# Differential attention: moving the combination of the two softmax maps from the vector engine to GpSimd

A Trainium2 kernel in raw Bass, reviewed for correctness before it was run.

## The reference

~~~python
import math
import jax
import jax.numpy as jnp
from jax import lax
import numpy as np
D_MODEL = 1024
BATCH = 1
SEQ = 1024
DEPTH = 2
GRID_W = 64
CTX_LEN = 256
ROPE_BASE = 10000.0
A_HEADS = 4
A_DQK = D_MODEL // (8 * A_HEADS)
A_DV = 2 * A_DQK
A_WIDTH = A_HEADS * A_DV
A_QK = A_HEADS * 2 * A_DQK
Q_BLOCK = 128
B_HEADS = 4
B_DK = D_MODEL // (4 * B_HEADS)
B_DV = D_MODEL // (4 * B_HEADS)
B_WIDTH = B_HEADS * B_DV
B_QK = B_HEADS * B_DK
RET_CHUNK = 128
RET_LOG_GAMMA = tuple(math.log(1.0 - 2.0 ** (-5 - h)) for h in range(B_HEADS))
C_GROUPS = 4
C_WIDTH = D_MODEL // 4
C_GW = C_WIDTH // C_GROUPS
POOL_WINDOWS = (2, 4, 8, 16)
D_WIDTH = D_MODEL // 4
CONV_K = 31
MIX_WIDTH = A_WIDTH + B_WIDTH + C_WIDTH + D_WIDTH
D_FF = ((8 * D_MODEL + 3 * 256 - 1) // (3 * 256)) * 256
COL_SIZES = (A_QK, A_WIDTH, B_QK, B_WIDTH, A_QK, B_QK, B_WIDTH, B_WIDTH, C_WIDTH, 2 * D_WIDTH)
CTX_COLS = A_QK + A_WIDTH + B_QK + B_WIDTH
IN_COLS = sum(COL_SIZES)
kernel_name = 'hybrid_diffusion_parallel_groups'
def _rms_norm(x, g, eps=1e-6):
    xf = x.astype(jnp.float32)
    y = xf * lax.rsqrt(jnp.mean(xf * xf, axis=-1, keepdims=True) + eps)
    return (y * g.astype(jnp.float32)).astype(x.dtype)
def _layer_norm(x, g, b, eps=1e-5):
    xf = x.astype(jnp.float32)
    mu = jnp.mean(xf, axis=-1, keepdims=True)
    var = jnp.mean(jnp.square(xf - mu), axis=-1, keepdims=True)
    y = (xf - mu) * lax.rsqrt(var + eps) * g.astype(jnp.float32) + b.astype(jnp.float32)
    return y.astype(x.dtype)
def _modulate(h, shift, scale):
    return h * (1 + scale) + shift
def _split_cols(u):
    parts, start = [], 0
    for size in COL_SIZES:
        if start >= u.shape[-1]:
            break
        parts.append(u[..., start:start + size])
        start += size
    return parts
def _axial_rope(row, col, d, dtype):
    n_freq = d // 4
    inv = ROPE_BASE ** (-jnp.arange(n_freq, dtype=jnp.float32) / n_freq)
    ang = jnp.concatenate([row.astype(jnp.float32)[:, None] * inv,
                           col.astype(jnp.float32)[:, None] * inv], axis=-1)
    return jnp.cos(ang).astype(dtype), jnp.sin(ang).astype(dtype)
def _apply_rope(x, cos, sin):
    x1, x2 = jnp.split(x, 2, axis=-1)
    return jnp.concatenate([x1 * cos - x2 * sin, x1 * sin + x2 * cos], axis=-1)
def _heads_qk(u):
    b, t, _ = u.shape
    return u.reshape(b, t, A_HEADS, 2, A_DQK).transpose(0, 2, 3, 1, 4)
def _heads_v(u, n_heads):
    b, t, w = u.shape
    return u.reshape(b, t, n_heads, w // n_heads).transpose(0, 2, 1, 3)
def _diff_attend(q, k, v, lam):
    s = jnp.einsum('bhcqd,bhckd->bhcqk', q, k, preferred_element_type=jnp.float32) * (A_DQK ** -0.5)
    p = jax.nn.softmax(s, axis=-1)
    w = p[:, :, 0] - lam * p[:, :, 1]
    return jnp.einsum('bhqk,bhkd->bhqd', w.astype(v.dtype), v)
def _diff_attn_blocks(q, k_all, v_all, lam):
    b, h, _, t, d = q.shape
    nb = t // Q_BLOCK
    qb = q.reshape(b, h, 2, nb, Q_BLOCK, d).transpose(3, 0, 1, 2, 4, 5)
    out = lax.map(lambda qi: _diff_attend(qi, k_all, v_all, lam), qb)
    return out.transpose(1, 2, 0, 3, 4).reshape(b, h, t, A_DV)
def _diff_head_out(o, g, lam_init):
    b, h, t, dv = o.shape
    o = _rms_norm(o.transpose(0, 2, 1, 3), g, eps=1e-5) * (1.0 - lam_init)
    return o.reshape(b, t, h * dv)
def _chunk(x):
    b, h, t, d = x.shape
    return x.reshape(b, h, t // RET_CHUNK, RET_CHUNK, d)
def _ret_scan(kc, vc, s0):
    c = kc.shape[3]
    lg = jnp.asarray(RET_LOG_GAMMA, jnp.float32)
    j = jnp.arange(c, dtype=jnp.float32)
    w_end = jnp.exp(lg[:, None] * (c - 1.0 - j))
    kv = jnp.einsum('bhncd,hc,bhnce->nbhde', kc.astype(jnp.float32), w_end,
                    vc.astype(jnp.float32))
    chunk_decay = jnp.exp(lg * c)[None, :, None, None]
    def step(s, kv_n):
        return chunk_decay * s + kv_n, s
    s_fin, s_prev = lax.scan(step, s0, kv)
    return s_prev, s_fin
def _ret_out(qc, kc, vc, s_prev):
    c = qc.shape[3]
    lg = jnp.asarray(RET_LOG_GAMMA, jnp.float32)
    j = jnp.arange(c, dtype=jnp.float32)
    dist = j[:, None] - j[None, :]
    dmat = jnp.where(dist >= 0, jnp.exp(lg[:, None, None] * jnp.maximum(dist, 0.0)), 0.0)
    qf, kf, vf = qc.astype(jnp.float32), kc.astype(jnp.float32), vc.astype(jnp.float32)
    scores = jnp.einsum('bhncd,bhnmd->bhncm', qf, kf) * dmat[None, :, None]
    y = jnp.einsum('bhncm,bhnme->bhnce', scores, vf)
    cross_decay = jnp.exp(lg[:, None] * (j + 1.0))
    y = y + jnp.einsum('bhncd,nbhde->bhnce', qf, s_prev) * cross_decay[None, :, None, :, None]
    b, h, n, _, dv = y.shape
    return y.reshape(b, h, n * c, dv)
def _retention(q, k, v, s0):
    qc, kc, vc = _chunk(q), _chunk(k), _chunk(v)
    s_prev, s_fin = _ret_scan(kc, vc, s0)
    return _ret_out(qc, kc, vc, s_prev), s_fin
def _head_layer_norm(y, dtype, eps=1e-6):
    b, h, t, d = y.shape
    mu = jnp.mean(y, axis=-1, keepdims=True)
    var = jnp.mean(jnp.square(y - mu), axis=-1, keepdims=True)
    yn = (y - mu) * lax.rsqrt(var + eps)
    return yn.transpose(0, 2, 1, 3).reshape(b, t, h * d).astype(dtype)
def _pool_mixer(u, w_pool_l, s_pool_l):
    b, t, cw = u.shape
    uf = u.astype(jnp.float32)
    csum = jnp.concatenate([jnp.zeros((b, 1, cw), jnp.float32), jnp.cumsum(uf, axis=1)], axis=1)
    pos = jnp.arange(t)
    parts = []
    for g, w in enumerate(POOL_WINDOWS):
        lo = jnp.clip(pos - w // 2, 0, t)
        hi = jnp.clip(pos + w - w // 2, 0, t)
        cs = csum[..., g * C_GW:(g + 1) * C_GW]
        mean = (cs[:, hi] - cs[:, lo]) / (hi - lo).astype(jnp.float32)[None, :, None]
        parts.append(mean - uf[..., g * C_GW:(g + 1) * C_GW])
    d = jnp.stack(parts, axis=2)
    y = jnp.einsum('btgc,gce->btge', d, w_pool_l.astype(jnp.float32)).reshape(b, t, cw)
    return (y * s_pool_l.astype(jnp.float32)).astype(u.dtype)
def _conformer_conv(u, conv_w_l, conv_b_l, ln_g_l, ln_b_l, w_pw2_l):
    a, g = jnp.split(u, 2, axis=-1)
    h = a * jax.nn.sigmoid(g)
    h = lax.conv_general_dilated(h, conv_w_l, window_strides=(1,),
                                 padding=[(CONV_K // 2, CONV_K // 2)],
                                 dimension_numbers=('NWC', 'WIO', 'NWC'),
                                 feature_group_count=D_WIDTH) + conv_b_l
    h = _layer_norm(h, ln_g_l, ln_b_l)
    return jax.nn.silu(h) @ w_pw2_l
def _swiglu(h, wg, wu, wd):
    return (jax.nn.silu(h @ wg) * (h @ wu)) @ wd
def _mixing(u_lat, u_ctx, w_in_l, w_out_l, lam, lam_init, g_subln_l, w_pool_l, s_pool_l,
            conv_w_l, conv_b_l, conv_ln_g_l, conv_ln_b_l, w_conv_out_l, rope_a, rope_b, last):
    dtype = u_lat.dtype
    bsz = u_lat.shape[0]
    p_lat = u_lat @ w_in_l
    p_ctx = u_ctx @ (w_in_l[:, :CTX_COLS] if last else w_in_l)
    kA_l, vA_l, kB_l, vB_l, qA_l, qB_l, gF_l, gB_l, pool_l, glu_l = _split_cols(p_lat)
    pc = _split_cols(p_ctx)
    qA = _apply_rope(_heads_qk(qA_l), *rope_a)
    kA_ctx = _heads_qk(pc[0])
    vA_ctx = _heads_v(pc[1], A_HEADS)
    kA_all = jnp.concatenate([kA_ctx, _apply_rope(_heads_qk(kA_l), *rope_a)], axis=3)
    vA_all = jnp.concatenate([vA_ctx, _heads_v(vA_l, A_HEADS)], axis=2)
    yA_lat = _diff_head_out(_diff_attn_blocks(qA, kA_all, vA_all, lam), g_subln_l, lam_init)
    k_scale = B_DK ** -0.5
    qB = _apply_rope(_heads_v(qB_l, B_HEADS), *rope_b)
    kB = _apply_rope(_heads_v(kB_l, B_HEADS), *rope_b) * k_scale
    vB = _heads_v(vB_l, B_HEADS)
    kB_ctx = _heads_v(pc[2], B_HEADS) * k_scale
    vB_ctx = _heads_v(pc[3], B_HEADS)
    s0 = jnp.zeros((bsz, B_HEADS, B_DK, B_DV), jnp.float32)
    flip = lambda t: jnp.flip(t, axis=2)
    if last:
        s_cf = _ret_scan(_chunk(kB_ctx), _chunk(vB_ctx), s0)[1]
        s_cb = _ret_scan(_chunk(flip(kB_ctx)), _chunk(flip(vB_ctx)), s0)[1]
    else:
        qB_ctx = _heads_v(pc[5], B_HEADS)
        yf_c, s_cf = _retention(qB_ctx, kB_ctx, vB_ctx, s0)
        yb_c, s_cb = _retention(flip(qB_ctx), flip(kB_ctx), flip(vB_ctx), s0)
        yB_ctx = (jax.nn.silu(pc[6]) * _head_layer_norm(yf_c, dtype)
                  + jax.nn.silu(pc[7]) * _head_layer_norm(flip(yb_c), dtype))
    yf = _retention(qB, kB, vB, s_cf)[0]
    yb = flip(_retention(flip(qB), flip(kB), flip(vB), s_cb)[0])
    yB_lat = jax.nn.silu(gF_l) * _head_layer_norm(yf, dtype) + jax.nn.silu(gB_l) * _head_layer_norm(yb, dtype)
    yC_lat = _pool_mixer(pool_l, w_pool_l, s_pool_l)
    yD_lat = _conformer_conv(glu_l, conv_w_l, conv_b_l, conv_ln_g_l, conv_ln_b_l, w_conv_out_l)
    y_lat = jnp.concatenate([yA_lat, yB_lat, yC_lat, yD_lat], axis=-1) @ w_out_l
    if last:
        return y_lat, None
    yA_ctx = _diff_head_out(_diff_attend(_heads_qk(pc[4]), kA_ctx, vA_ctx, lam), g_subln_l, lam_init)
    yC_ctx = _pool_mixer(pc[8], w_pool_l, s_pool_l)
    yD_ctx = _conformer_conv(pc[9], conv_w_l, conv_b_l, conv_ln_g_l, conv_ln_b_l, w_conv_out_l)
    y_ctx = jnp.concatenate([yA_ctx, yB_ctx, yC_ctx, yD_ctx], axis=-1) @ w_out_l
    return y_lat, y_ctx
def setup_inputs(seed: int = 0) -> dict:
    key = jax.random.key(seed)
    ks = jax.random.split(key, 28)
    L, D = DEPTH, D_MODEL
    def nrm(k, shape, s):
        return jax.random.normal(k, shape, jnp.float32) * s
    def gain(k, shape):
        return 1.0 + 0.1 * jax.random.normal(k, shape, jnp.float32)
    return {
        'x': nrm(ks[0], (BATCH, SEQ, D), 1.0),
        'c': nrm(ks[1], (BATCH, D), 1.0),
        'ctx': nrm(ks[2], (BATCH, CTX_LEN, D), 1.0),
        'c_ctx': nrm(ks[3], (D,), 1.0),
        'w_ada': nrm(ks[4], (L, D, 6 * D), 0.5 * D ** -0.5),
        'b_ada': nrm(ks[5], (L, 6 * D), 0.02),
        'g_pre_mix': gain(ks[6], (L, D)),
        'g_post_mix': gain(ks[7], (L, D)),
        'g_pre_ffn': gain(ks[8], (L, D)),
        'g_post_ffn': gain(ks[9], (L, D)),
        'w_in': nrm(ks[10], (L, D, IN_COLS), D ** -0.5),
        'w_out': nrm(ks[11], (L, MIX_WIDTH, D), MIX_WIDTH ** -0.5),
        'lam_q1': nrm(ks[12], (L, A_DQK), 0.1),
        'lam_k1': nrm(ks[13], (L, A_DQK), 0.1),
        'lam_q2': nrm(ks[14], (L, A_DQK), 0.1),
        'lam_k2': nrm(ks[15], (L, A_DQK), 0.1),
        'g_subln': gain(ks[16], (L, A_DV)),
        'w_pool': nrm(ks[17], (L, C_GROUPS, C_GW, C_GW), C_GW ** -0.5),
        's_pool': 0.5 + 0.1 * jax.random.normal(ks[18], (L, C_WIDTH), jnp.float32),
        'conv_w': nrm(ks[19], (L, CONV_K, 1, D_WIDTH), CONV_K ** -0.5),
        'conv_b': nrm(ks[20], (L, D_WIDTH), 0.02),
        'conv_ln_g': gain(ks[21], (L, D_WIDTH)),
        'conv_ln_b': nrm(ks[22], (L, D_WIDTH), 0.02),
        'w_conv_out': nrm(ks[23], (L, D_WIDTH, D_WIDTH), D_WIDTH ** -0.5),
        'w_ffn_gate': nrm(ks[24], (L, D, D_FF), D ** -0.5),
        'w_ffn_up': nrm(ks[25], (L, D, D_FF), D ** -0.5),
        'w_ffn_down': nrm(ks[26], (L, D_FF, D), D_FF ** -0.5),
    }
def reference(x, c, ctx, c_ctx, w_ada, b_ada, g_pre_mix, g_post_mix, g_pre_ffn, g_post_ffn,
              w_in, w_out, lam_q1, lam_k1, lam_q2, lam_k2, g_subln, w_pool, s_pool,
              conv_w, conv_b, conv_ln_g, conv_ln_b, w_conv_out, w_ffn_gate, w_ffn_up, w_ffn_down):
    t_len = x.shape[1]
    ROWS = t_len // GRID_W
    row = jnp.repeat(jnp.arange(ROWS, dtype=jnp.int32), GRID_W)
    col = jnp.tile(jnp.arange(GRID_W, dtype=jnp.int32), ROWS)
    rope_a = _axial_rope(row, col, A_DQK, x.dtype)
    rope_b = _axial_rope(row, col, B_DK, x.dtype)
    sc = jax.nn.silu(c)
    scc = jax.nn.silu(c_ctx)
    h_lat, h_ctx = x, ctx
    for l in range(DEPTH):
        last = l == DEPTH - 1
        mod_lat = (sc @ w_ada[l] + b_ada[l])[:, None, :]
        mod_ctx = (scc @ w_ada[l] + b_ada[l])[None, None, :]
        sm, cm, gm, sf, cf, gf = jnp.split(mod_lat, 6, axis=-1)
        sm_c, cm_c, gm_c, sf_c, cf_c, gf_c = jnp.split(mod_ctx, 6, axis=-1)
        lam_init = 0.8 - 0.6 * math.exp(-0.3 * l)
        lam = (jnp.exp(jnp.sum(lam_q1[l] * lam_k1[l]).astype(jnp.float32))
               - jnp.exp(jnp.sum(lam_q2[l] * lam_k2[l]).astype(jnp.float32)) + lam_init)
        u_lat = _modulate(_rms_norm(h_lat, g_pre_mix[l]), sm, cm)
        u_ctx = _modulate(_rms_norm(h_ctx, g_pre_mix[l]), sm_c, cm_c)
        y_lat, y_ctx = _mixing(u_lat, u_ctx, w_in[l], w_out[l], lam, lam_init, g_subln[l],
                               w_pool[l], s_pool[l], conv_w[l], conv_b[l], conv_ln_g[l],
                               conv_ln_b[l], w_conv_out[l], rope_a, rope_b, last)
        h_lat = h_lat + gm * _rms_norm(y_lat, g_post_mix[l])
        f_lat = _swiglu(_modulate(_rms_norm(h_lat, g_pre_ffn[l]), sf, cf),
                        w_ffn_gate[l], w_ffn_up[l], w_ffn_down[l])
        h_lat = h_lat + gf * _rms_norm(f_lat, g_post_ffn[l])
        if not last:
            h_ctx = h_ctx + gm_c * _rms_norm(y_ctx, g_post_mix[l])
            f_ctx = _swiglu(_modulate(_rms_norm(h_ctx, g_pre_ffn[l]), sf_c, cf_c),
                            w_ffn_gate[l], w_ffn_up[l], w_ffn_down[l])
            h_ctx = h_ctx + gf_c * _rms_norm(f_ctx, g_post_ffn[l])
    return h_lat
_drawn_inputs = setup_inputs
def setup_inputs(seed=0):
    import zlib
    import numpy as np
    out = dict(_drawn_inputs(seed))
    spreads = {}
    factors = {'lam_q1': 26.857,
     'lam_k1': 5.361,
     'lam_q2': 8.0,
     'lam_k2': 200.0,
     'conv_b': 8.0,
     'conv_ln_g': 2.724,
     'conv_ln_b': 35.899,
     'g_subln': 3.816,
     's_pool': 3.522}
    for name, (base, spread) in spreads.items():
        noise = np.random.default_rng([zlib.crc32(name.encode()), seed]).standard_normal(out[name].shape)
        drawn = base * np.exp(spread * noise) if base else spread * noise
        out[name] = jnp.asarray(drawn.astype(out[name].dtype))
    for name, factor in factors.items():
        out[name] = (out[name] * factor).astype(out[name].dtype)
    return out
~~~

## The kernel before

This version passed the check below.

Parts that the change does not touch are left out, as marked.

~~~python
import math
from contextlib import ExitStack
import numpy as np
import concourse.bass as bass
from concourse import mybir
ALU = mybir.AluOpType
ACT = mybir.ActivationFunctionType
AX = mybir.AxisListType
F32 = mybir.dt.float32
F16 = mybir.dt.float16
P = 128
D = 1024
KD = D // P
LAYERS = 2
CTX, LAT = 256, 1024
TOK = CTX + LAT
NTILE = TOK // P
CT = CTX // P
DFF = 2816
NF = DFF // P
FPARTS = (8, 6, 8)
NIN = 22
HA, DQ, DV = 4, 32, 64
HB, DK = 4, 64
TAPS, HALF = 31, 15
PADW = HALF + CTX + HALF + LAT + HALF
SEG = ((HALF, 0, CTX), (2 * HALF + CTX, CTX, LAT))
WS, XS = 64.0, 16.0
UNS = 1.0 / (WS * XS)
H, U, G, Y = 0, 8, 16, 24
CD_UNITS, B_UNITS, A_UNITS = 6, 10, 6
LAYER_UNITS = NIN + 2 * KD + 4 * FPARTS[0] + KD * (len(FPARTS) + 1)
LAM_INIT = [0.8 - 0.6 * math.exp(-0.3 * l) for l in range(LAYERS)]
LOG_GAMMA = [math.log(1.0 - 2.0 ** (-5 - h)) for h in range(HB)]
SCORE = DQ ** -0.5 / (XS * XS)
SMALLS = {"g_pre": KD * 2, "g_post": KD * 2, "conv_w": 2 * TAPS, "conv_b": 2, "ln_g": 2, "ln_b": 2,
          "s_pool": 2, "g_sub": 1}
SM_AT = {}
# ... lines 39 to 42 left out
SM_W = _at
# ... lines 44 to 57 left out
STEPS = norm_steps()
H_STEPS = [s for s in STEPS if s[0] % 2 == 0]
Y_STEPS = [s for s in STEPS if s[0] % 2]
# ... lines 61 to 70 left out
class Chain:
    def __init__(self, eng, s):
        self.eng, self.s, self.base, self.k = eng, s, 0, 0
    def link(self, ins):
        ins.then_inc(self.s, 1)
        self.k += 1
        self.eng.wait_ge(self.s, self.base + self.k)
    def mark(self, ins):
        ins.then_inc(self.s, 1)
        self.k += 1
        return self.k
    def reach(self, k):
        self.eng.wait_ge(self.s, self.base + k)
    def enter(self, r, per):
        self.outer = self.base + self.k
        self.base, self.k = self.outer + r * per, 0
    def leave(self, n, per):
        assert self.k == per, (self.k, per)
        self.base, self.k = self.outer + n * per, 0
def build(nc, a, out):
    with ExitStack() as ctx:
        def sb(name, shape, dt=F32):
            return ctx.enter_context(nc.sbuf_tensor(name, shape, dt))
        def sem(name):
            return ctx.enter_context(nc.semaphore(name))
        R = sb("R", [P, 32, TOK])
        X = sb("X", [P, 4 * PADW])
# ... lines 98 to 103 left out
        SW = sb("SW", [P, 768])
        T = sb("T", [P, 1024])
# ... lines 106 to 121 left out
        PS = ctx.enter_context(nc.psum_tensor("PS", [P, 8, 512], F32))
        R16 = R[:, :, :].rearrange("p r t -> p (r t)").bitcast(F16).rearrange("p (r t) -> p r t", r=32)
        PSF = PS[:, :, :].rearrange("p b t -> p (b t)")
# ... lines 125 to 156 left out
        RB = R[:, 18:20, :].rearrange("p r t -> p (r t)")
# ... lines 158 to 164 left out
        KV_BANKS = ((7, 4), (5, 2))
# ... lines 166 to 169 left out
        AO = R[:, U + 7, 0:768].rearrange("p (i h e) -> p i h e", i=3, h=HA)
# ... lines 171 to 179 left out
        PAIRS = KD // 2
        PER_LAYER = dict(
            cd_tab=64, pads_zero=1, glu=2, conv=TAPS * 4, pooled=2, pool_ps=6, pool_hi=6, pool_done=6,
            mean_ps=1, centered=2, cd_sq=2, var_ps=1, ln_root=1, zed=2, zed_tanh=2, silu=2, pw_ps=6, pw_hi=6, pw_done=6,
            b_tab=32, gate_tanh=4, roped_ps=12, roped=12, d_tab=16,
            states_zero=1, tr_ps=NTILE, v_tok=NTILE, k_tok=NTILE, vw=NTILE, vw_fwd=NTILE, kv_ps=NTILE, state=NTILE - 1, kv_fwd=NTILE - 1,
            state_fwd=NTILE - 1,
            sc_ps=NTILE, masked=NTILE, y_ps=NTILE, y_mid=NTILE, y_root=NTILE, y_norm=NTILE,
            yt_ps=NTILE, yb_sum=NTILE, yb_hi=NTILE, yb_done=NTILE,
            a_tab=32, stk_tab=16, swapped=16 * 4 * (P // 16), cosed=12, rot=12, rot_hi=12, rot_lo=12, stk_ps=48, stk_act=36, stk_dve=12,
            a_ps=8, a_out=8, vt_ps=NTILE, vt_done=NTILE, g_tanh=2 * FPARTS[0], ffn_hi=2 * FPARTS[0], ffn_lo=2 * FPARTS[0],
            t_sum=4 * PAIRS, t_hi=4 * PAIRS, t_lo=4 * PAIRS,
            s_sum=4 * (NF - FPARTS[0]), s_hi=7 * (NF - FPARTS[0]), s_lo=7 * (NF - FPARTS[0]), s_done=7 * (NF - FPARTS[0]),
            s_first=NF - FPARTS[0], s_read=7 * (NF - FPARTS[0]), s_tanh=2 * (NF - FPARTS[0]),
            s_prod=3 * (NF - FPARTS[0]), s_half=2 * (NF - FPARTS[0]), s_low=2 * (NF - FPARTS[0]))
        S = {n: sem(n) for n in
             ("consts smalls b_ada csil c_tanh lam_dots lam_exp ada_used ada_rows ada_done pick vec_ready small_const w_hi w_lo units "
              "slot_free act_own dve_own pool_own h_in out_done y_sq_ready y_sq_used h_sq_ready h_sq_used sumsq mean_sq root diag spread inv u_scaled u_hi u_done h_rows h_saved h_back "
              "o_ps o_sum o_var o_pow o_norm ot_ps ot_hi ot_done").split()}
        S |= {n: sem(n) for n in PER_LAYER}
        gu_landed = [sem(f"gu_landed{j}") for j in range(2)]
        ada_landed = [sem(f"ada_landed{i}") for i in range(KD)]
        w_landed = [sem(f"w_landed{j}") for j in range(2)]
        ffn_ring_landed = [sem(f"ffn_ring_landed{j}") for j in range(2)]
        ring_landed = [sem(f"ring_landed{j}") for j in range(3)]
        S |= {n: sem(n) for n in "scores nbias maxed exps w wt_ps wt pv pv_out".split()}
        X16 = X[:, :].bitcast(F16)
        STACK_BANKS = (6, 7, 0, 3)
        VALUE_BANKS = (1, 4, 2, 5)
        def arow(i):
            return R[:, H + i, :]
        def arow16(i, c0, c1):
            return R16[:, H + i, c0:c1]
        def swap_row(i):
            return R[:, (H + 6, H + 7, U, U + 1)[i], :]
        TILE_TURNS = 3
        TAIL = 2
        def a_units(l):
            return [(v, 0 if v >= 20 else first_tok(l)) for v in (18, 19, 20, 21)]
        def a_chunks(l):
            return [(v, c0, c1, c0 == tr, c1 == TOK) for v, tr in a_units(l) for c0, c1 in spans(tr)]
        def a_turns(l):
            n = TILE_TURNS * (NTILE - first_tok(l) // P)
            steps = [(c, k, c1 - c0) for c, (_, c0, c1, _, _) in enumerate(a_chunks(l)) for k in range(KD) if c and c < len(a_chunks(l)) - TAIL]
            total, cum, turns = sum(w for _, _, w in steps), 0, [[] for _ in range(n)]
            for c, k, w in steps:
                turns[min(n - 1, cum * n // total)].append((c, k))
                cum += w
            return turns
        def a_done(l):
# ... lines 230 to 271 left out
        UK = gemm_list()
# ... lines 273 to 275 left out
        h_save = nc.dram_tensor("h_save", (KD, P, TOK), F32, kind="Internal").ap()
        R_H16 = R16[:, H:H + KD, :].rearrange("p r t -> p (r t)")
        R_Y = R[:, Y:Y + KD, :].rearrange("p r t -> p (r t)")
# ... lines 279 to 291 left out
        SAVED = ((0,), (1,), (2,), (3,), (4,), (5,), (6,), (7,))
        PRODUCTS = (0, "t2", "t3", "t1", "t4", 2, 3)
        READ = (None, 1, 2, 4, 5, 6, 7)
        S_SUMS = X[:, 3200:3200 + 2048].rearrange("p (s k m) -> p s k m", s=4, k=PAIRS)
        S_OF = {1: 1, 2: 2, 3: 0, 6: 3}
        S_RAW = {0: (0, 0), 4: (1, PAIRS), 5: (0, PAIRS)}
# ... lines 298 to 304 left out
        def s_place(nf, t):
            x = s_slot(nf, t)
            return x // 2, PAIRS * (x % 2)
        def s_base(l, q, per):
            return per * (l * (NF - FPARTS[0]) + sum(FPARTS[1:q]))
        def s_ahead(nf, t):
# ... lines 311 to 323 left out
        B_ORDER = [1, 0] + list(range(NTILE - 1, CT - 1, -1))
# ... lines 325 to 337 left out
        OUT_SLOTS = ({"sum1": 0, "root1": 1, "rows": ((), (), (0, 1, 2, 3), (4, 5, 6, 7), (), (), (), ()),
# ... lines 339 to 341 left out
        END_SLOTS = dict(OUT_SLOTS[0], u=((),) * 6 + ((0, 1, 2), (3, 4)))
        GATE_SLOTS = {"sum1": 0, "root1": 1, "spread1": 2,
# ... lines 344 to 346 left out
        LAST_SLOTS = {"sum1": 0, "root1": 1, "rows": ((), (), (0, 1, 2), (3, 4, 5), (6, 7), (), (), ()),
# ... lines 348 to 352 left out
        def attend_runs(l):
            runs = [("l", CT, NTILE - CT, NTILE)]
            return runs if first_tok(l) else [("c", 0, CT, CT)] + runs
        def tiles_before(l, run):
            return l * NTILE + (CT if run == "l" and not first_tok(l) else 0)
        def heads_before(l, run, name):
            total = 0
            for x in range(l + 1):
                for kind, _, nt, nk in attend_runs(x):
# ... lines 362 to 365 left out
                    total += HA * nt * per
        def key_groups(nk):
            return [(g, min(4, nk - g)) for g in range(0, nk, 4)]
        def turned(p, w):
# ... lines 370 to 374 left out
        ADA_FIRST = 2 * KD
        SUM_AT = 3
        ADA_GROUP = 4
        ADA_PER = (3, 4)
        ADA_FFN = 3 * KD
        ADA_SLOTS = (3, 2)
        ADA_COL = TOK
        ADA_STEPS = ({0: (0,), 1: (1,), 3: (2,)}, {0: (0,), 1: (1,), 2: (2,), 3: (3,)})
# ... lines 383 to 386 left out
        def evacuated(unit):
            return unit - ADA_FIRST + ADA_FIRST // ADA_GROUP
        def ada_step(l, run, h):
            return ADA_STEPS[l].get(h, ()) if run == "l" else ()
        ffn_ring = [T[:, :], X[:, 0:1024]]
# ... lines 392 to 554 left out
        def _(pe):
# ... lines 556 to 604 left out
            def first_columns(l, n0, n1):
                t0, c1 = first_tok(l), halves(l - 1)[0][1]
                for n in range(n0, n1):
# ... lines 608 to 611 left out
                    pair_row(j, k, t0, TOK, ((t0, c1),), goes_on=(t0,))
            def gemm(u0, n, K, row0, t0, then=lambda i, j, r: None, rows_from=None, t1=TOK, half_of=None, first_unit=None):
                def body(i, j, r):
                    first = isinstance(i, int) and i == 0
# ... lines 616 to 678 left out
            def strassen(l, q, nf):
# ... lines 680 to 682 left out
                for t in range(7 * nf):
                    p, b = divmod(t, 7)
                    tokens = PRODUCTS[b]
                    pe.wait_ge(S["s_lo"], done + t + 1)
                    prev = s_free(nf, t)
                    if prev is None:
# ... lines 689 to 707 left out
            def down_first(l, q, nf, t0, t1):
                pe.wait_ge(S["s_read"], s_base(l, q, 7) + 7 * (nf - 1) + READ[4])
                gemm_unit(unit0(l, "down", q), 0, nf, G, t0, s_base(l, q, 2), t1, ready=("s_low", 2))
                pe.wait_ge(S["s_read"], s_base(l, q, 7) + 7 * nf)
            def attend(l, run, t_first, nt, nk):
                s, before = (lambda n: S[n]), (lambda n: heads_before(l, run, n))
                groups = key_groups(nk)
                NG, keys, done = len(groups), nk * P, tiles_before(l, run)
                def scores(r, h, c, shape=None):
                    n = 4 * r + h
                    if not (isinstance(r, int) and n == 0):
                        pe.wait_ge(s("exps"), 2 * n + (c - 1) + before("exps"))
                    if shape is not None:
                        modulation_end(*shape)
                    for k0 in range(0, keys, 512):
                        k1 = min(k0 + 512, keys)
                        if c and k0 == 1024 and not (isinstance(r, int) and n < 2):
                            pe.wait_ge(s("wt"), NG * n - NG + before("wt"))
                        last = mm(slot(c)[:, k0:k1], Qst[:, 2 * h + c, bass.ds((t_first + r) * P, P)],
                                  Kst[:, 2 * h + c, k0:k1], start=True, stop=True)
                    last.then_inc(s("scores"), 1)
                def turn(r, h, p):
                    n = 4 * r + h
                    k0, m = groups[p]
                    if p == 0:
                        pe.wait_ge(s("w"), n + 1 + before("w"))
                    if p == 2:
                        pe.wait_ge(s("exps"), (2 * n + 4 if not (isinstance(r, int) and n == 4 * nt - 1) else 2 * n + 2) + before("exps"))
                    elif not (isinstance(r, int) and n == 0 and p == 0):
                        pe.wait_ge(s("wt"), NG * n + p + before("wt"))
                    o = turned(p, m * P)
                    for i in range(m):
                        last = nc.tensor.transpose(o[:, i * P:(i + 1) * P],
                                                   Wt[h % 2][:, (k0 + i) * P:(k0 + i + 1) * P], ident[:, :])
                    last.then_inc(s("wt_ps"), 1)
                def values(r, h, p):
                    n = 4 * r + h
                    k0, m = groups[p]
                    pe.wait_ge(s("wt"), NG * n + (p + 1) + before("wt"))
                    for i in range(m):
                        k, b = k0 + i, DV * ((k0 + i) % 2)
                        last = mm(pv_head[b:b + DV, :], vtok[:, k, h * DV:(h + 1) * DV],
                                  WTb(h, p)[:, i * P:(i + 1) * P], start=(k < 2), stop=(k >= nk - 2))
                    last.then_inc(s("pv"), 1)
                def token_major(r):
                    pe.wait_ge(s("pv_out"), 4 * r + HA + before("pv_out"))
                    for h in range(HA):
                        last = mm(o_cols[:, h * DV:(h + 1) * DV], headT[:, h, :], halfsum, start=True, stop=True)
# ... lines 756 to 764 left out
                def turn_out(r):
                    pe.wait_ge(S["o_norm"], r + (done + 1))
                    for j in range(2):
                        last = nc.tensor.transpose(o_cols[:, j * P:(j + 1) * P],
# ... lines 769 to 771 left out
                def tile(r, first=False, last=False):
                    for h in range(HA):
# ... lines 774 to 779 left out
                        if early:
                            pe.wait_ge(s("pv_out"), 4 * r + (h - 2) + before("pv_out"))
                            modulation(r, h)
                        if h == 2 and not first:
                            token_major(r - 1)
                        if h == 3 and not first:
                            pe.wait_ge(s("pv_out"), 4 * r + 1 + before("pv_out"))
                            turn_out(r - 1)
                        if h or not first:
# ... lines 789 to 791 left out
                        else:
                            pe.wait_ge(s("exps"), 8 * nt - 1 + before("exps"))
                            modulation_end(r, h - 1)
                        if h > 2 or not first:
                            pe.wait_ge(s("pv_out"), 4 * r + (h - 2) + before("pv_out"))
                        if h == 2 and not first:
                            pe.wait_ge(S["o_sum"], r + done)
                        if h == 3 and not first:
                            pe.wait_ge(S["ot_done"], r + done)
                        if not early:
                            modulation(r, h)
# ... lines 803 to 812 left out
                for h in (HA - 2, HA - 1):
                    if h == HA - 1:
                        turn(nt - 1, h, 0)
                    for p in range(1, NG):
                        turn(nt - 1, h, p)
                    pe.wait_ge(s("pv_out"), 4 * nt - HA + h + before("pv_out"))
                    for p in range(NG):
                        values(nt - 1, h, p)
# ... lines 821 to 840 left out
            for l in range(LAYERS):
                t0 = first_tok(l)
                sp0 = spans(t0)
                u0 = unit0(l, "in")
                pe.wait_ge(S["inv"], step_of(4 * l, int(l > 0)) + 1)
                if l:
                    c1 = halves(l - 1)[0][1]
# ... lines 848 to 1030 left out
                for run, t_first, nt, nk in attend_runs(l):
                    attend(l, run, t_first, nt, nk)
                    pe.wait_ge(S["ot_done"], tiles_before(l, run) + nt)
                (x0, x1), (y0, y1) = halves(l)
                last_q = len(FPARTS) - 1
# ... lines 1036 to 1079 left out
        def _(act):
            A = nc.scalar.activation
# ... lines 1082 to 1103 left out
            def strassen(l, q, nf):
# ... lines 1105 to 1115 left out
                for t in range(7 * nf):
# ... lines 1117 to 1120 left out
                    if t == 7 * nf - 1:
                        act.wait_ge(S["s_done"], done + 7 * nf - 2)
                        u = unit0(l, "down", q)
                        hi_part(u, 0, UK[u])
                    if b == 0:
                        if p:
                            gate_tanh(p - 1, 1)
                            half_hi(p - 1, 0)
                        act.wait_ge(S["s_done"], done + t + 1)
                        for o, w, _ in pieces(l):
                            last = A(s_temp(l, 0)[:, o:o + w], s_bank(nf, t, o, w), ACT.Copy)
# ... lines 1132 to 1185 left out
            def norm_slot(i, slots, k):
# ... lines 1187 to 1193 left out
                for d in slots["u"][i]:
                    modulated(k + 1, d)
            def attend(l, run, t_first, nt, nk):
                s, before = (lambda n: S[n]), (lambda n: heads_before(l, run, n))
                groups = key_groups(nk)
                NG, keys, done = len(groups), nk * P, tiles_before(l, run)
                def exps(r, h, c):
                    n = 4 * r + h
                    if c:
                        act.wait_ge(s("maxed"), n + 1 + before("maxed"))
                        own.link(A(nbias[:, h % 2, c:c + 1], smax[:, h % 2, c:c + 1], ACT.Copy, scale=-SCORE))
                    else:
                        act.wait_ge(s("nbias"), n + 1 + before("nbias"))
                    if not (isinstance(r, int) and n < 2):
                        act.wait_ge(s("w"), n - 1 + before("w"))
                    A((P1, P2)[c][h % 2][:, 0:keys], slot(c)[:, 0:keys], ACT.Exp, scale=SCORE,
                      bias=nbias[:, h % 2, c:c + 1], accum_out=den[:, h % 2, c:c + 1]).then_inc(s("exps"), 1)
                def wt_copy(r, h, p):
                    n = 4 * r + h
                    w = groups[p][1] * P
                    act.wait_ge(s("wt_ps"), NG * n + (p + 1) + before("wt_ps"))
                    if p or not (isinstance(r, int) and n < 2):
                        if not (isinstance(r, int) and n == 0):
                            act.wait_ge(s("pv"), (NG * n + (p + 1 - (NG if p else 2 * NG))) + before("pv"))
                    A(WTb(h, p)[:, 0:w], turned(p, w), ACT.Copy).then_inc(s("wt"), 1)
                def pv_copy(r, h):
                    headed(r, h)
                    if not (isinstance(r, int) and r == 0):
                        act.wait_ge(S["o_ps"], r + done)
                    A(headT[:, h, :], pv_head, ACT.Copy).then_inc(s("pv_out"), 1)
                def out_hi(r):
                    act.wait_ge(S["ot_ps"], r + (done + 1))
                    A(hlr(Y, 2, 0, (t_first + r) * P, P), o_cols.rearrange("p (j t) -> p j t", j=2),
                      ACT.Copy, scale=sm(l, "g_sub")).then_inc(S["ot_hi"], 1)
                def headed(r, h):
                    act.wait_ge(s("pv"), NG * (4 * r + h + 1) + before("pv"))
                def modulation_rows(r, h):
                    for i in ada_step(l, run, h):
# ... lines 1232 to 1269 left out
            act.wait_ge(S["lam_dots"], 1)
            A(lamv[:, 4:8], lamv[:, 0:4], ACT.Exp).then_inc(S["lam_exp"], 1)
            act.wait_ge(S["h_in"], 16 * KD)
            for d in range(KD):
# ... lines 1274 to 1506 left out
        def _(dve):
            TS, TT, STT = nc.vector.tensor_scalar, nc.vector.tensor_tensor, nc.vector.scalar_tensor_tensor
            RED = nc.vector.tensor_reduce
# ... lines 1510 to 1525 left out
            def strassen(l, q, nf):
                done, read, prod, low = s_base(l, q, 7), s_base(l, q, 7), s_base(l, q, 3), s_base(l, q, 2)
                def gather(t, dst, src, after):
                    p, b = divmod(t, 7)
                    dve.wait_ge(S["s_done"], done + t + 1)
                    if after:
                        dve.wait_ge(S["s_read"], read + 7 * p + after)
# ... lines 1533 to 1645 left out
            def add_rows(k, row0, rows):
# ... lines 1647 to 1656 left out
                for x, d in enumerate(rows):
                    mark = own.base + own.k
                    if x + 1 < len(rows):
                        scale(rows[x + 1])
                    dve.wait_ge(S["dve_own"], mark)
                    for st, c0, c1 in streams(a0, a1):
                        last = STT(R[:, H + d, c0:c1], R[:, row0 + d, c0:c1], vv(l, 2, norm, st, d),
# ... lines 1664 to 1677 left out
            def attend(l, run, t_first, nt, nk):
                s, before = (lambda n: S[n]), (lambda n: heads_before(l, run, n))
                groups = key_groups(nk)
                NG, keys, done = len(groups), nk * P, tiles_before(l, run)
                def maxima(r, h, c):
                    n = 4 * r + h
                    dve.wait_ge(s("scores"), 2 * n + (c + 1) + before("scores"))
                    red = RED(smax[:, h % 2, c:c + 1], slot(c)[:, 0:keys], AX.X, ALU.max)
                    if c:
                        red.then_inc(s("maxed"), 1)
                        return
                    return own.mark(red)
                def bias(r, h, maximum):
                    n = 4 * r + h
                    own.reach(maximum)
                    if not (isinstance(r, int) and n < 2):
                        dve.wait_ge(s("exps"), 2 * n - 3 + before("exps"))
                    TS(nbias[:, h % 2, 0:1], smax[:, h % 2, 0:1], -SCORE, lamv[:, 12 + l:13 + l],
                       ALU.mult, ALU.add).then_inc(s("nbias"), 1)
                def inverse(r, h):
                    dve.wait_ge(s("exps"), 2 * (4 * r + h) + 2 + before("exps"))
                    return own.mark(nc.vector.reciprocal(rec[:, h, :], den[:, h % 2, :]))
                def combine(r, h, inverted, norm=None):
                    n = 4 * r + h
                    own.reach(inverted)
                    ratio = own.mark(STT(beta[:, 0:1], den[:, h % 2, 0:1], lamv[:, 10 + l:11 + l], rec[:, h, 1:2], ALU.mult, ALU.mult))
                    if h == HA - 1:
                        own.mark(TS(rinv, rec[:, :, 0], 1.0 / XS, None, ALU.mult))
                    if norm is not None:
                        out_norm(norm)
                    own.reach(ratio)
                    if not (isinstance(r, int) and n < 2):
                        dve.wait_ge(s("wt_ps"), NG * n - NG + before("wt_ps"))
                    STT(Wt[h % 2][:, 0:keys], P2[h % 2][:, 0:keys], beta[:, 0:1], P1[h % 2][:, 0:keys],
                        ALU.mult, ALU.add).then_inc(s("w"), 1)
                def out_sum(r):
                    dve.wait_ge(S["o_ps"], r + (done + 1))
                    TT(AO[:, 0, :, :], o_cols.rearrange("p (h e) -> p h e", h=HA),
                       rinv[:, :].rearrange("p (h e) -> p h e", e=1).to_broadcast([P, HA, DV]), ALU.mult).then_inc(S["o_sum"], 1)
                    dve.wait_ge(S["o_sum"], r + (done + 1))
                    own.link(TT(AO[:, 1, :, :], AO[:, 0, :, :], AO[:, 0, :, :], ALU.mult))
                    own.link(RED(st8[:, 0, 0:4], AO[:, 1, :, :], AX.X, ALU.add))
                    TS(st8[:, 1, 0:4], st8[:, 0, 0:4], 1.0 / DV, 1e-5, ALU.mult, ALU.add).then_inc(S["o_var"], 1)
                def out_norm(r):
                    dve.wait_ge(S["o_pow"], r + (done + 1))
                    if not (isinstance(r, int) and r == 0):
                        dve.wait_ge(S["ot_ps"], r + done)
                    TT(AO[:, 2, :, :], AO[:, 0, :, :], st8[:, 2, 0:4].rearrange("p (h e) -> p h e", e=1).to_broadcast([P, HA, DV]),
                       ALU.mult).then_inc(S["o_norm"], 1)
                def out_lo(r):
                    dve.wait_ge(S["ot_hi"], r + (done + 1))
                    STT(hlr(Y, 2, 1, (t_first + r) * P, P), o_cols.rearrange("p (j t) -> p j t", j=2),
                        sm(l, "g_sub"), hlr(Y, 2, 0, (t_first + r) * P, P), ALU.mult, ALU.subtract).then_inc(S["ot_done"], 1)
                def tile(r, first=False):
                    for h in range(HA):
                        maximum = maxima(r, h, 0)
                        if h or not first:
                            inverted = inverse(*back(r, h, 1))
                        bias(r, h, maximum)
                        if h or not first:
                            combine(*back(r, h, 1), inverted, r - 1 if h == 3 and not first else None)
                        maxima(r, h, 1)
                        if h == 2 and not first:
                            out_sum(r - 1)
                        if h == 3 and not first:
                            out_lo(r - 1)
                per = 4 + 8 + 1 + 2
                tile(0, first=True)
                with dve.Fori(1, nt) as r:
                    own.enter(r - 1, per)
                    tile(r)
                own.leave(nt - 1, per)
                combine(nt - 1, HA - 1, inverse(nt - 1, HA - 1))
                out_sum(nt - 1)
                out_norm(nt - 1)
                out_lo(nt - 1)
            def modulation(group, first, n, col):
                dve.wait_ge(S["ada_done"], first + n)
                dve.wait_ge(S["b_ada"], 16 * group + 16)
                mod = T[:, 384:384 + 2 * n]
                own.link(TT(mod.rearrange("p (m s) -> p m s", s=2), PSF[:, col:col + 2 * n].rearrange("p (m s) -> p m s", s=2),
                            bada[:, 0:n].rearrange("p (m s) -> p m s", s=1).to_broadcast([P, n, 2]), ALU.add))
                for b in range(n // KD):
                    l, m = divmod(first // KD + b, 6)
                    norm, kind = divmod(m, 3)
                    src = mod[:, 2 * KD * b:2 * KD * (b + 1)].rearrange("p (d s) -> p s d", s=2)
                    gain = sm(l, "g_post" if kind == 2 else "g_pre", KD * norm, KD).rearrange(
                        "p (s d) -> p s d", s=1).to_broadcast([P, 2, KD])
                    if kind == 0:
                        last = TS(vec[:, l, 1, norm], src, XS, None, ALU.mult)
                    elif kind == 1:
# ... lines 1769 to 1775 left out
            own.link(TT(T[:, 256:384].rearrange("p (m e) -> p m e", m=4), lamq[:, :, 0, :], lamq[:, :, 1, :], ALU.mult))
            RED(lamv[:, 0:4], T[:, 256:384].rearrange("p (m e) -> p m e", m=4), AX.X, ALU.add).then_inc(S["lam_dots"], 1)
            dve.wait_ge(S["c_tanh"], 1)
            cs = csil[:, :, :].rearrange("p k s -> p (k s)")
# ... lines 1780 to 1805 left out
            for l in range(LAYERS):
# ... lines 1807 to 1809 left out
                NS = len(segs(l))
# ... lines 1811 to 1818 left out
                def tap(j, n):
                    for x, (p0, c0, w) in enumerate(segs(l)):
# ... lines 1821 to 1825 left out
                        else:
                            dve.wait_ge(S["conv"], at("conv", l) + j * TAPS * NS + NS * n + (x + 1 - NS))
                            STT(acc, src, wv, acc, ALU.mult, ALU.add).then_inc(S["conv"], 1)
                for i in range(CD_UNITS):
                    if i == 0:
# ... lines 1831 to 1868 left out
                for j in range(2):
                    acc = R[:, Y + 6 + j, t0:]
                    STT(acc, slot(0, t0), -1.0 / 256, acc, ALU.mult, ALU.add).then_inc(S["centered"], 1)
                lo_part(u0 + 17, 1, KD)
                dve.wait_ge(S["ln_root"], at("ln_root", l) + 1)
# ... lines 1874 to 1917 left out
                NQ = NTILE - tq
# ... lines 1919 to 2025 left out
                for q, nf, h, a0, a1, done in ffn_passes(l):
                    def ffn_evac(i, j, r):
                        if j == 0:
                            dve.wait_ge(S["g_tanh"], at("g_tanh", l) + r + (done + 1))
                            STT(xrow(2)[:, a0:a1], xrow(1)[:, a0:a1], 1.0, slot(0, a0, a1), ALU.add, ALU.mult).then_inc(S["slot_free"], 1)
                        else:
                            dve.wait_ge(S["units"], i + (unit0(l, "gu", q, h) + 1))
                            dve.wait_ge(S["slot_free"], i + unit0(l, "gu", q, h))
                            STT(xrow(3)[:, a0:a1], xrow(2)[:, a0:a1], 2.0 ** -17, slot(1, a0, a1), ALU.mult, ALU.mult).then_inc(S["slot_free"], 1)
                            dve.wait_ge(S["ffn_hi"], at("ffn_hi", l) + r + (done + 1))
                            TT(R16[:, bass.ds(G + r, 1), TOK + a0:TOK + a1], xrow(3)[:, a0:a1].rearrange("p (a t) -> p a t", a=1),
                               R16[:, bass.ds(G + r, 1), a0:a1], ALU.subtract).then_inc(S["ffn_lo"], 1)
# ... lines 2038 to 2071 left out
                    for half, (b0, b1) in enumerate(halves(l)):
                        for i in range(KD):
# ... lines 2074 to 2081 left out
                            row = R[:, Y + i, b0:b1]
                            STT(row, slot(i % 2, b0, b1), UNS, row, ALU.mult, ALU.add).then_inc(S["slot_free"], 1)
                k = step_of(4 * l + 3, 1)
                if l < LAYERS - 1:
# ... lines 2086 to 2102 left out
        def _(pool):
            TT = nc.gpsimd.tensor_tensor
# ... lines 2105 to 2135 left out
            for l in range(LAYERS):
# ... lines 2137 to 2160 left out
                    for half, w in ((0, a_), (64, b_)):
                        for p0, c0, n in segs(l):
                            last = TT(R[half:half + 64, Y + 2 + j, c0:c0 + n], w[half:half + 64, p0:p0 + n],
                                      R[half:half + 64, H + 5 + j, c0:c0 + n], ALU.mult)
                    own.link(last)
                    for p0, c0, n in segs(l):
                        last = TT(R[:, Y + 2 + j, c0:c0 + n], R[:, Y + 2 + j, c0:c0 + n], src[:, p0:p0 + n], ALU.subtract)
                    last.then_inc(S["pooled"], 1)
                    pool.wait_ge(S["pooled"], at("pooled", l) + j + 1)
                pool.wait_ge(S["silu"], at("silu", l) + 2)
                pool.memset(Sf[:, 0, :], 0.0)
                pool.memset(Sb[:, B_ORDER[0], :], 0.0).then_inc(S["states_zero"], 1)
                pool.wait_ge(S["pw_ps"], at("pw_ps", l) + 2 * len(spans(t0)))
                for i in range(NTILE):
                    pool.wait_ge(S["v_tok"], at("v_tok", l) + i + 1)
                    if i >= 2:
                        pool.wait_ge(S["kv_ps"], at("kv_ps", l) + i - 1)
                    TT(heads(vw_fwd[:, (i % 2) * 256:(i % 2) * 256 + 256]), heads(vtok[:, B_ORDER[i], :]), by_head(8, 0),
                       ALU.mult).then_inc(S["vw_fwd"], 1)
                pool.wait_ge(S["a_tab"], at("a_tab", l) + 32)
                for i, c0, c1 in rotary(l):
                    pool.wait_ge(S["swapped"], at("swapped", l) + 16 * (i + 1) * (P // 16))
                    TT(arow(i)[:, c0:c1], arow(i)[:, c0:c1], rope_cos[:, c0:c1], ALU.mult).then_inc(S["cosed"], 1)
                for run, t_first, nt, nk in attend_runs(l):
                    done = tiles_before(l, run)
                    with pool.Fori(0, nt) as r:
                        pool.wait_ge(S["o_var"], r + (done + 1))
                        TT(st8[:, 2, 0:4], st8[:, 1, 0:4], nhalf[:, 0:1].to_broadcast([P, 4]),
                           ALU.pow).then_inc(S["o_pow"], 1)
                k1, k3 = step_of(4 * l + 1, 0), step_of(4 * l + 3, 0)
                for d in range(KD):
                    add_square(k1, d)
                for i in range(KD):
                    norm_slot(i, OUT_SLOTS[l], k1)
                    add_square(step_of(4 * l + 1, 1), i)
                for i in range(2 * FPARTS[0]):
                    norm_slot(i, GATE_SLOTS, step_of(4 * l + 1, 1))
                pool.wait_ge(S["u_done"], rows_before(4 * l + 2, 1) + KD)
                for k in range(PAIRS):
                    for m in range(4):
                        dst = t_row(l, 4 * k + m)
                        for o, w, (c1, c2) in pieces(l):
                            row = lambda r, part, c: half_row(U + k + (PAIRS if r else 0), part, c, c + w, l)
                            d = dst[:, o:o + w]
                            if m == 0:
                                own.link(TT(d, row(0, 0, c2), row(0, 0, c1), ALU.subtract))
                                own.link(TT(d, d, row(0, 1, c2), ALU.add))
                                last = TT(d, d, row(0, 1, c1), ALU.subtract)
                            elif m == 1:
                                own.link(TT(d, row(1, 0, c2), t_row(l, 4 * k)[:, o:o + w], ALU.subtract))
                                last = TT(d, d, row(1, 1, c2), ALU.add)
                            elif m == 2:
                                own.link(TT(d, row(1, 0, c2), row(0, 0, c2), ALU.subtract))
                                own.link(TT(d, d, row(1, 1, c2), ALU.add))
# ... lines 2215 to 2246 left out
def _tables():
# ... lines 2248 to 2250 left out
    def rope(d):
# ... lines 2252 to 2256 left out
        C[:, CTX:] = np.tile(np.concatenate([c, c]), (P // d, 1))
        Sn[:, CTX:] = np.tile(np.concatenate([-s, s]), (P // d, 1))
# ... lines 2259 to 2298 left out
def layout(i):
    L = LAYERS
# ... lines 2301 to 2329 left out
def kernel(**inputs):
# ... lines 2331 to 2334 left out
    aps = {k: nc.dram_tensor("in_" + k, v.shape, mybir.dt.from_np(v.dtype), kind="ExternalInput").ap() for k, v in arrays.items()}
    out = nc.dram_tensor("out", (KD, P, LAT), F32, kind="ExternalOutput").ap()
# ... lines 2337 to 2341 left out
~~~

## The change

The change takes the wide pass `Wt = P2 * beta + P1` off the vector engine, which also carries the score maxima and the output statistics. The vector engine now computes only the per-row ratio, into one of two `beta` columns, and signals it on the new semaphore `ratio`. GpSimd waits for that ratio, scales `P2` in place, adds `P1` into `Wt` and signals `w`. The head-norm power, already on GpSimd, is interleaved with the combinations at the point where each tile needs it.

~~~diff
--- before.py
+++ after.py
@@ -201,9 +201,9 @@
         ada_landed = [sem(f"ada_landed{i}") for i in range(KD)]
         w_landed = [sem(f"w_landed{j}") for j in range(2)]
         ffn_ring_landed = [sem(f"ffn_ring_landed{j}") for j in range(2)]
         ring_landed = [sem(f"ring_landed{j}") for j in range(3)]
-        S |= {n: sem(n) for n in "scores nbias maxed exps w wt_ps wt pv pv_out".split()}
+        S |= {n: sem(n) for n in "scores nbias maxed exps ratio w wt_ps wt pv pv_out".split()}
         X16 = X[:, :].bitcast(F16)
         STACK_BANKS = (6, 7, 0, 3)
         VALUE_BANKS = (1, 4, 2, 5)
         def arow(i):
@@ -1699,18 +1699,14 @@
                     return own.mark(nc.vector.reciprocal(rec[:, h, :], den[:, h % 2, :]))
                 def combine(r, h, inverted, norm=None):
                     n = 4 * r + h
                     own.reach(inverted)
-                    ratio = own.mark(STT(beta[:, 0:1], den[:, h % 2, 0:1], lamv[:, 10 + l:11 + l], rec[:, h, 1:2], ALU.mult, ALU.mult))
+                    STT(beta[:, h % 2:h % 2 + 1], den[:, h % 2, 0:1], lamv[:, 10 + l:11 + l], rec[:, h, 1:2],
+                        ALU.mult, ALU.mult).then_inc(s("ratio"), 1)
                     if h == HA - 1:
                         own.mark(TS(rinv, rec[:, :, 0], 1.0 / XS, None, ALU.mult))
                     if norm is not None:
                         out_norm(norm)
-                    own.reach(ratio)
-                    if not (isinstance(r, int) and n < 2):
-                        dve.wait_ge(s("wt_ps"), NG * n - NG + before("wt_ps"))
-                    STT(Wt[h % 2][:, 0:keys], P2[h % 2][:, 0:keys], beta[:, 0:1], P1[h % 2][:, 0:keys],
-                        ALU.mult, ALU.add).then_inc(s("w"), 1)
                 def out_sum(r):
                     dve.wait_ge(S["o_ps"], r + (done + 1))
                     TT(AO[:, 0, :, :], o_cols.rearrange("p (h e) -> p h e", h=HA),
                        rinv[:, :].rearrange("p (h e) -> p h e", e=1).to_broadcast([P, HA, DV]), ALU.mult).then_inc(S["o_sum"], 1)
@@ -1740,9 +1736,9 @@
                         if h == 2 and not first:
                             out_sum(r - 1)
                         if h == 3 and not first:
                             out_lo(r - 1)
-                per = 4 + 8 + 1 + 2
+                per = 4 + 4 + 1 + 2
                 tile(0, first=True)
                 with dve.Fori(1, nt) as r:
                     own.enter(r - 1, per)
                     tile(r)
@@ -2181,13 +2177,26 @@
                 for i, c0, c1 in rotary(l):
                     pool.wait_ge(S["swapped"], at("swapped", l) + 16 * (i + 1) * (P // 16))
                     TT(arow(i)[:, c0:c1], arow(i)[:, c0:c1], rope_cos[:, c0:c1], ALU.mult).then_inc(S["cosed"], 1)
                 for run, t_first, nt, nk in attend_runs(l):
-                    done = tiles_before(l, run)
-                    with pool.Fori(0, nt) as r:
-                        pool.wait_ge(S["o_var"], r + (done + 1))
+                    done, NG, keys = tiles_before(l, run), len(key_groups(nk)), nk * P
+                    before = lambda name: heads_before(l, run, name)
+                    def combine(n):
+                        pool.wait_ge(S["ratio"], n + 1 + before("ratio"))
+                        if n >= 2:
+                            pool.wait_ge(S["wt_ps"], NG * n - NG + before("wt_ps"))
+                        own.link(nc.gpsimd.tensor_scalar(P2[n % 2][:, 0:keys], P2[n % 2][:, 0:keys], beta[:, n % 2:n % 2 + 1],
+                                                         None, ALU.mult))
+                        TT(Wt[n % 2][:, 0:keys], P2[n % 2][:, 0:keys], P1[n % 2][:, 0:keys], ALU.add).then_inc(S["w"], 1)
+                    def out_root(r):
+                        pool.wait_ge(S["o_var"], r + done + 1)
                         TT(st8[:, 2, 0:4], st8[:, 1, 0:4], nhalf[:, 0:1].to_broadcast([P, 4]),
                            ALU.pow).then_inc(S["o_pow"], 1)
+                    for n in range(HA * nt):
+                        if n % HA == 2 and n > HA:
+                            out_root(n // HA - 1)
+                        combine(n)
+                    out_root(nt - 1)
                 k1, k3 = step_of(4 * l + 1, 0), step_of(4 * l + 3, 0)
                 for d in range(KD):
                     add_square(k1, d)
                 for i in range(KD):
~~~

## The check

The check is the build for the chip, then a run in the instruction-level simulator with its race detector on. The run must end, and the outputs must be finite and agree with the reference within bounds. The ways it can end:

A. it passes
B. a data race: two accesses to the same memory (SBUF, PSUM or DRAM) that nothing orders, a PSUM bank conflict among them
C. a semaphore race: a wait that different increments can meet, or an increment or clear that is not ordered with a wait and can change what the wait sees
D. deadlock or hang: instructions wait on each other for ever, whether the build finds the cycle, the simulator stops, or the run times out
E. NaN or inf turns up in an output or on the way
F. wrong values: finite, but they differ from the reference by more than the check allows
G. a read of memory that was never written or still holds another tile's data, or an access out of bounds
H. the build refuses the kernel: no space, an operand or instruction that the hardware rules do not allow, or a check of the builder such as low-precision accumulation
I. the chip stops the program with an error

## The review, before the run

**P1, P2 and den.** `exps` for head n waits for `w` at n-1, so heads up to n-2 are combined. `w` now comes from GpSimd's add, which follows the linked in-place scale and the wait on `ratio`. The vector engine reads `den` in `inverse` and in the ratio, both no later than `ratio`. The reuse is safe. GpSimd's read of `P1` and `P2` is covered by `ratio`, which follows the wait on `exps` at 2n+2.

**beta.** The write for head n follows `exps` of head n, hence `w` of head n-2, hence GpSimd's read of the same column. This is safe if `beta` has two columns; its declaration is hidden.

**Wt.** `NG * n - NG` covers the transposes of heads 0 to n-2. Heads 0 and 1 of a later run follow the previous run's `out_root(nt - 1)`, which follows `o_var`, `o_ps` and every transpose. Safe.

**Counts.** Each tile gives 4 increments of `ratio` and 4 of `w`, matching `n + 1 + before(...)` if `heads_before` defaults to one per head. The vector chain marks 4 maxima, 4 inverses, 1 `rinv` and 2 links, which is 11 = `4 + 4 + 1 + 2`. GpSimd's chain advances in an unrolled loop. By the visible list there are about 147 semaphores, below the 256 on the core, of which some are reserved.

**Deadlock.** GpSimd runs combine(4r+1), `out_root(r-1)`, combine(4r+2). The vector engine signals ratio 4r+1, runs `out_sum(r-1)`, signals ratio 4r+2, then waits for `o_pow`. Neither waits for later work of the other. For nt = 2 the roots come at n = 6 and at the end, two in all.

**Numerics and legality.** The product and sum are the same, split in two. GpSimd touches only SBUF, and its scale is linked before the add.

**rinv, the least trusted place.** `own.mark(TS(rinv, ...))` signals `dve_own` but does not wait. `out_sum` later reads `rinv` on the same engine after waiting only for `o_ps`.

- Inside the loop this is closed. `rinv` of tile r-1 is written at h = 0. At h = 1, `bias` reaches a maximum marked later on the same chain, and `out_sum(r - 1)` runs at h = 2.
- After the loop the order is `combine(nt - 1, HA - 1, inverse(nt - 1, HA - 1))`, then `out_sum(nt - 1)`. From `own.leave`, the inverse is mark 1 and `own.reach` waits for 1. The ratio goes to `ratio`, and `rinv` is mark 2. Nothing waits for mark 2 before `out_sum` reads `rinv`; the next chain wait is the link on `AO[:, 1]`, after that read.

Before the change, the wide vector instruction came after `rinv` and signalled `w`. The path `w`, `wt_ps`, `wt`, `pv`, `pv_out`, `o_ps` therefore started behind `rinv`.

Now the path starts at `ratio`, which is issued before `rinv`, and runs through GpSimd. Neither `w` nor `o_ps` says anything about `rinv`. No other vector increment sits between `rinv` and `out_sum` in this tail, and `maxed` and `nbias` are all earlier.

The Trainium skill's page "VectorE: DVE Perf Modes" says the pipeline drain does not make a same-engine read-after-write safe. This kernel guards such pairs elsewhere, for example by waiting on `o_sum` right after producing it. The values would probably come out right in practice, because the GpSimd, TensorE and ScalarE path is long. The race detector should still find the pair unordered, first in the context run's tail of layer 0.

Chances: A 13%, B 74%, C 2%, D 3%, E 1%, F 1%, G 3%, H 3%, I 0%.

Forecast: B

## The result

The version failed with a data race.

~~~text
RaceCondition: Single-core race (core 0)
READ(st8) without proper synchronization with prior op WRITE(st8) which is DVE instruction #546, but this READ is only synchronized with DVE instructions through #545.
Prior Instruction I-21524 : DVE TensorScalarPtr out=[dt.float32@st8_set+20:[[32, 128], [1, 4]]] in=[dt.float32@st8_set+24:[[32, 128], [2, 4]], 0.0625] op0=AluOpType.mult reverse0=False op1=AluOpType.bypass reverse1=False apply_transpose=False is_tensor_scalar_addr=False is_scalar_tensor_tensor=False is_tensor_tensor_scan=False negate_second_output=False  update:S[dve_own]++1
Current Instruction I-21526 : DVE TensorTensor wait:S[o_ps]>=2 out=[dt.float32@R_set+19200:[[40960, 128], [1, 256]]] in=[dt.float32@PS_set+3840:[[4096, 128], [1, 256]], dt.float32@st8_set+20:[[32, 128], [1, 4], [0, 64]]] op=AluOpType.mult  update:S[o_sum]++1
~~~

## The repair

A later version passed the same check. Against the failing version:

~~~diff
--- before.py
+++ after.py
@@ -1697,19 +1697,21 @@
                 def inverse(r, h):
                     dve.wait_ge(s("exps"), 2 * (4 * r + h) + 2 + before("exps"))
                     return own.mark(nc.vector.reciprocal(rec[:, h, :], den[:, h % 2, :]))
                 def combine(r, h, inverted, norm=None):
                     n = 4 * r + h
                     own.reach(inverted)
                     STT(beta[:, h % 2:h % 2 + 1], den[:, h % 2, 0:1], lamv[:, 10 + l:11 + l], rec[:, h, 1:2],
                         ALU.mult, ALU.mult).then_inc(s("ratio"), 1)
                     if h == HA - 1:
-                        own.mark(TS(rinv, rec[:, :, 0], 1.0 / XS, None, ALU.mult))
+                        scaled = own.mark(TS(rinv, rec[:, :, 0], 1.0 / XS, None, ALU.mult))
+                        if isinstance(r, int) and r == nt - 1:
+                            own.reach(scaled)
                     if norm is not None:
                         out_norm(norm)
                 def out_sum(r):
                     dve.wait_ge(S["o_ps"], r + (done + 1))
                     TT(AO[:, 0, :, :], o_cols.rearrange("p (h e) -> p h e", h=HA),
                        rinv[:, :].rearrange("p (h e) -> p h e", e=1).to_broadcast([P, HA, DV]), ALU.mult).then_inc(S["o_sum"], 1)
                     dve.wait_ge(S["o_sum"], r + (done + 1))
                     own.link(TT(AO[:, 1, :, :], AO[:, 0, :, :], AO[:, 0, :, :], ALU.mult))
                     own.link(RED(st8[:, 0, 0:4], AO[:, 1, :, :], AX.X, ALU.add))
~~~

## Why

The fault is a read of `rinv` that lost its ordering when the wide instruction left the vector engine. `combine` computes `rinv` for the last head of a tile with `own.mark(TS(rinv, rec[:, :, 0], 1.0 / XS, None, ALU.mult))`. `mark` increments `dve_own` but, unlike `link`, does not wait. `out_sum` then reads `rinv` on the same engine after one wait, `dve.wait_ge(S["o_ps"], r + (done + 1))`.

Before the change, `combine` issued ratio, `rinv`, and then the wide `STT` that incremented `w`. The chain to `o_ps` runs `w`, `wt_ps`, `wt`, `pv`, `pv_out`, `o_ps`. It started at an instruction issued after `rinv`, so reaching `o_ps` implied that `rinv` was done. No line stated this as a purpose of `w`; it followed from program order.

After the change, the vector engine's last contribution to that chain is the ratio `STT`, which increments `ratio` and is issued before `rinv`. GpSimd waits for `ratio` and increments `w`. Waiting for `o_ps` therefore covers the vector engine only up to the ratio instruction. The message has this shape: the write is DVE instruction #546, and the read is synchronized only "through #545". In the code the instruction issued just before `rinv` is the ratio.

The message also places the fault. The read waits for `S[o_ps]>=2`. In layer 0 the context run has `done` = 0 and nt = 2, so `r + (done + 1)` is 2 only for r = 1. That is the call `out_sum(nt - 1)` after the loop. The loop's single trip, r = 1, calls `out_sum(0)`, which waits for 1, and the latent run starts at 3. The operands agree: the write takes `in` with stride 2 and the constant 0.0625, which is `1.0 / XS`, and the read broadcasts four values over 64 columns.

Inside the loop the pair is closed. `rinv` of tile r-1 is marked at h = 0. At h = 1 `bias` calls `own.reach(maximum)` for a maximum marked later on the same chain, and `out_sum(r - 1)` comes at h = 2. After the loop no such wait stands between `combine` and `out_sum`.

The repair keeps the mark as `scaled` and adds `own.reach(scaled)` under `isinstance(r, int) and r == nt - 1`. The condition selects the tail. In `tile(0, first=True)` the combination of the preceding head is skipped at h = 0, and in the loop the last head combined is that of tile r-1, which is never `nt - 1`. The vector engine now waits for `rinv` to complete before it reaches `out_sum`, so this is a true ordering and not a silenced check. `reach` adds no increment, so `per` stays 11. Every changed line belongs to the cure, and the move to GpSimd is kept. The later version passed the same check.

The output shows one race. The tails of the latent runs in both layers have the same code and so the same gap, but no report on them is shown. In the passing run the check found no further fault of the change.

## On a chip

Harm is possible in principle: the Trainium skill's page "VectorE: DVE Perf Modes" says the drain after an instruction does not make a same-engine read-after-write safe. Here the read also waits for `o_ps`, whose path begins at the ratio issued just before `rinv` and passes through wide GpSimd work, transposes, copies and matmuls, so the four-column write would very probably have landed long before. That estimate rests on the code; no chip run is shown.

## The review in hindsight

The review was right in letter, buffer and place. The deciding step was to ask what increment follows `rinv` before `out_sum` in the tail: "Nothing waits for mark 2 before `out_sum` reads `rinv`", and to notice that `w` now starts from `ratio`, "which is issued before `rinv`".

It also separated the loop, where the wait in `bias` closes the pair, from the tail, where none does. It predicted "first in the context run's tail of layer 0", which the wait value 2 in the message confirms. The other items it called safe are borne out by the later version, which changed none of them and passed. No real flaw stands out.

## What to carry to other kernels

When an instruction moves to another engine, list everything its semaphore increment used to prove about earlier instructions on the old engine, not only its own operands. A small result issued beside it may have been ordered only because that increment came later. Check the code after a loop separately, since waits that close a pair inside the loop may belong to the next step of the loop and be missing in the tail. A marked but unawaited result on the same engine still needs, before its reader, a wait that covers it or an explicit drain.
